# A change to a kernel

A Trainium2 kernel in raw Bass. Each change is traced through the code before it is run; then its result is given, and at the end why.

## The inputs

From the reference program:

~~~python
D_MODEL = 1024
BATCH = 1
SEQ = 256
DEPTH = 1
GRID_W = 64
CTX_LEN = 256
N_MIXERS = 2
A_HEADS = 4
A_DK = 128
A_DV = 256
N_DIR = 2
CHUNK = 64
D_FF = 2816
EPS = 1e-6
A_PROJ = 2 * A_HEADS * A_DK + A_HEADS * A_DV + D_MODEL + 2 * N_DIR * A_HEADS
N_A = sum(1 for i in range(DEPTH) if i % N_MIXERS == 0)
N_B = DEPTH - N_A
DEPTH_2 = 2
N_A_LAYERS = DEPTH_2 // 2
N_B_LAYERS = DEPTH_2 - N_A_LAYERS
N_SUBLAYERS = 3
GLA_HEADS = 4
GLA_DK = D_MODEL // 2 // GLA_HEADS
GLA_DV = D_MODEL // GLA_HEADS
GLA_GATE_RANK = 16
GLA_TAU = 16.0
GLA_CHUNK = 64
MLA_HEADS = 8
QK_NOPE = 128
QK_ROPE = 64
V_HEAD = 128
KV_LORA = 256
Q_LORA = 384
ROPE_THETA = 10000.0
Q_BLOCK = 128
MAX_POS_OFFSET = 1024
_drawn_inputs = setup_inputs
def setup_inputs(seed=0):
    out = dict(first_inputs(seed))
    for name, value in second_inputs(seed + 1).items():
        if name != "x":
            out[name + "_2"] = value
    return out
def setup_inputs(seed=0):
    import zlib
    import numpy as np
    out = dict(_drawn_inputs(seed))
    spreads = {}
    factors = {'g_ffn': 3.145,
     'a_head_gain': 5.197,
     'f_b_conv': 8.0,
     'kv_cond_b_2': 8.0,
     'mla_g_q_2': 3.983}
    for name, (base, spread) in spreads.items():
        noise = np.random.default_rng([zlib.crc32(name.encode()), seed]).standard_normal(out[name].shape)
        drawn = base * np.exp(spread * noise) if base else spread * noise
        out[name] = __import__('jax').numpy.asarray(drawn.astype(out[name].dtype))
    for name, factor in factors.items():
        out[name] = (out[name] * factor).astype(out[name].dtype)
    return out
~~~

## The kernel

This version passes the check below. Parts that the changes do not touch are left out, as marked.

~~~python
import concourse.bass as bass
from concourse import mybir
from contextlib import ExitStack
import numpy as np
D, SEQ, FF = 1024, 256, 2816
P = 128
DT = D // P
FT = FF // P
HEADS, DK, DV, CHUNK = 4, 128, 256, 64
MLA_HEADS, ROPE, Q_LORA = 8, 64, 384
EPS = 1e-6
TILES = 16
CW = TILES * P
FFN_CHUNKS = FT + FT // 2
C_LSTM = DT
C_FFN = [25, 58, 108, 141, 186]
# ... lines 17 to 19 left out
N_CHUNKS = C_FFN[-1] + FFN_CHUNKS
# ... lines 21 to 26 left out
FIRST_MODS = 16
# ... lines 28 to 30 left out
STAGES = ["lstm", "f0", "f1", "gla", "f2", "f3", "mla", "f4"]
NEXT = dict(zip(STAGES, ["f0", "f1", "gla", "f2", "f3", "mla", "f4", None]))
# ... lines 33 to 54 left out
def build(nc, w_stream, m_stream, w_gup, xT, ctxT, c_cols, c_row, c2_row, cols_d, const_d,
# ... lines 56 to 58 left out
    LN_EXP = "natural_log_exp_and_others"
    ctx = ExitStack()
    with ctx:
# ... lines 62 to 72 left out
        mring = sb("mring", [P, 2, D])
        X = sb("X", [P, 2, D])
# ... lines 75 to 77 left out
        cb = sb("cb", [P, D])
# ... lines 79 to 106 left out
        mrow = at("mrow", 4, [4, FIRST_MODS * P])
# ... lines 108 to 111 left out
        gfin = at("gfin", 0, [P, D])
        GU = at("GU", 0, [P, 2, 2, SEQ])
        XN = at("XN", 4, [P, D])
# ... lines 115 to 131 left out
        GV = at("GV", 24, [P, 2, D])
# ... lines 133 to 140 left out
        VM = at("VM", 8, [P, 2, D])
# ... lines 142 to 163 left out
        banks = ctx.enter_context(nc.psum_tensor("bank", [P, 8, 512], f32))
        bank = [banks[:, b] for b in range(8)]
# ... lines 166 to 175 left out
        s_hi, s_lo, s_pe = sem("chunk_rounded"), sem("chunk_rest"), sem("chunk_used")
# ... lines 177 to 182 left out
        units, units_ahead = [0], {}
# ... lines 184 to 193 left out
        def act_split(act, c):
# ... lines 195 to 197 left out
            if c >= HI_SLOTS:
                act.wait_ge(s_pe, c - HI_SLOTS + 1)
            nc.scalar.activation(w_hi(c, 0, CW), raw[:, c % RAW_SLOTS], ACT.Copy).then_inc(s_hi, 1)
        def dve_split(dve, c):
            if c >= N_CHUNKS:
                return
            units_ahead[c] = units[0]
            dve.wait_ge(s_hi, c + 1)
            nc.vector.tensor_tensor(w_lo(c, 0, CW), raw[:, c % RAW_SLOTS], w_hi(c, 0, CW).bitcast(f32),
                                    ALU.subtract).then_inc(s_lo, 1)
# ... lines 208 to 231 left out
        def pe_pair(pe, c, bk, hi=hhi, lo=hlo, last=True, wait=None, between=None):
# ... lines 233 to 240 left out
            if last:
                ins.then_inc(s_pe, 1)
        def pe_first_chunks(pe, u0, parts):
            for k in range(DT):
                pe.wait_ge(s_h, u0 + k + 1)
                for c, b, tiles in parts:
# ... lines 247 to 249 left out
                    if k == DT - 1:
                        ins.then_inc(s_pe, 1)
        def pe_wide(pe, c, k0, outs, his, los):
# ... lines 253 to 257 left out
            ins.then_inc(s_pe, 1)
# ... lines 259 to 262 left out
        def out_ready(stage, t, h):
            i = 2 * t + h
            return (s_pe, OUT_LAST[stage] + 1) if i == 3 else (s_yb, 3 * STAGES.index(stage) + i + 1)
        def tok(buf, k, t):
            return buf[:, k, t * P:(t + 1) * P]
        def pe_out_chunk(pe, c, k0, hi, lo, first, fourth=None):
            for g in range(2):
                for t, h in GROUPS:
                    if fourth is not None and (t, h, g) == (1, 1, 0):
                        pe.wait_ge(*fourth)
                    ins = mm3w(out_bank(t, h), c, g * D + h * 512, tok(hi, k0 + g, t), tok(lo, k0 + g, t),
                               first and g == 0)
            ins.then_inc(s_pe, 1)
        TAIL = [(i, n) for i in range(4) for n in range(2)]
        HEAD_TAIL = [(0, 0), (1, 0), (2, 0), (0, 1), (1, 1), (2, 1), (3, 0), (3, 1)]
        def pe_out_last(pe, c0, k0, hi, lo, order=TAIL, first=lambda: None, second=lambda: None, mid=None):
            for i, n in order:
# ... lines 280 to 284 left out
                for g in range(2):
# ... lines 286 to 288 left out
                    ins = mm3w(out_bank(t, h), c0 + n, g * D + h * 512, tok(hi, k, t), tok(lo, k, t), False)
                if i == 3:
                    ins.then_inc(s_pe, 1)
# ... lines 292 to 295 left out
        N_X1, N_CTX, N_GHEAD, N_KVL, N_QL = 0, 1, 2, 6, 7
        def sq(n):
            return SQF if n < N_KVL else SQL
        def act_squares(act, n, src, wait=None, table=True):
            if table:
                act.preload_act_table_set(LN_EXP)
# ... lines 302 to 315 left out
        def act_rstd(act, n, dim):
            act.wait_ge(s_stat, n + 1)
            if n:
                act.wait_ge(s_rstd, n)
            nc.scalar.activation(lnt[:], bank[7][:, (n % 2) * SEQ:(n % 2 + 1) * SEQ], ACT.Ln, bias=eps[:, 0:1],
                                 scale=1.0 / dim).then_inc(s_ln, 1)
            act.wait_ge(s_ln, n + 1)
            nc.scalar.activation(rstd[:, n % 2], lnt[:], ACT.Exp, scale=-0.5).then_inc(s_rstd, 1)
# ... lines 324 to 339 left out
        for _name in ("x1", "ctx", "f0", "f1", "gla", "f2", "f3", "kv", "mla", "f4"):
            MODULATED[_name] = _n
            _n += 8 if _name in ("x1", "ctx") else 4 if _name == "kv" else 10
        def dve_modulate(dve, n, A, sh, stage, src, hi=hhi, lo=hlo):
# ... lines 344 to 357 left out
        def act_modulate(act, sh, stage, hi=hhi):
# ... lines 359 to 363 left out
        for _name in ("x1", "ctx", "lstm_y", "f0", "f1", "gla", "gla_y", "f2", "f3", "kv", "mla", "mla_y", "f4"):
# ... lines 365 to 379 left out
        PRE = {"f0": (24, 32, 2), "f1": (M_COND[0], M_COND[0] + 8, 3), "gla": (M_COND[0] + 24, M_COND[0] + 32, 4),
# ... lines 381 to 383 left out
        POST_COEF = {"f1": 10, "gla": 11, "f2": 12, "f3": 13, "mla": 14, "f4": 15}
# ... lines 385 to 388 left out
        OUT_LAST = {"lstm": C_LSTM + 16, "gla": C_GLA + 16, "mla": C_MLA_OUT + 3}
        for _f in range(5):
            OUT_LAST[f"f{_f}"] = C_FFN[_f] + FFN_CHUNKS - 1
# ... lines 392 to 420 left out
        def dve_half(dve, n):
# ... lines 422 to 426 left out
            nc.vector.tensor_scalar(uu[:, n:n + 1], ss[:, n, 0:1], 1.0 / D, EPS, ALU.mult, ALU.add).then_inc(s_uu, 1)
        def act_row_rstd(act, n, src, wait, out=False, between=None):
# ... lines 429 to 443 left out
            alink(act, nc.scalar.activation(rl[:, n:n + 1], ss[:, n, 1:2], ACT.Ln, bias=uu[:, n:n + 1], scale=1.0 / D))
            nc.scalar.activation(rr[:, n:n + 1], rl[:, n:n + 1], ACT.Exp, scale=-0.5).then_inc(s_rr, 1)
        def act_boundary(act, stage):
            pre = NEXT[stage]
            act.preload_act_table_set(LN_EXP)
# ... lines 449 to 615 left out
        def mods(dve, n):
            for _ in range(n):
                dve_mod_unit(dve, units[0])
                units[0] += 1
        def dve_mod_bias(dve, a, b):
            dve.wait_ge(s_mused, b - FIRST_MODS)
            link(dve, nc.vector.tensor_tensor(mod[:, a:b], mod[:, a:b], cols[:, a:b], ALU.add))
# ... lines 623 to 626 left out
        def dve_gate_coef(dve, stage):
            if stage in PLAIN:
                a = 16 if stage == "lstm" else 40
                dve.wait_ge(s_mused, a + 8 - FIRST_MODS)
                nc.vector.tensor_tensor(mod[:, a:a + 8], mod[:, a:a + 8], cols[:, a:a + 8], ALU.add).then_inc(s_cgo, 1)
                return
            layer, sub, w = {"f1": (0, 0, 0.5), "gla": (0, 1, 1.0), "f2": (0, 2, 0.5),
                             "f3": (1, 0, 0.5), "mla": (1, 1, 1.0), "f4": (1, 2, 0.5)}[stage]
            a = M_COND[layer] + (3 * sub + 2) * DT
            nc.vector.scalar_tensor_tensor(out=coef[:, POST_COEF[stage]], in0=mod[:, a:a + DT], scalar=w,
                                           in1=ng(layer, sub, 1), op0=ALU.mult, op1=ALU.mult).then_inc(s_cgo, 1)
        def dve_pre_coef(dve, pre):
# ... lines 639 to 643 left out
            else:
                layer, sub = {"f1": (0, 0), "gla": (0, 1), "f2": (0, 2), "f3": (1, 0), "mla": (1, 1), "f4": (1, 2)}[pre]
# ... lines 646 to 661 left out
        def pe_ffn(pe, f):
            c0, name = C_FFN[f], f"f{f}"
            pe.wait_ge(s_lo, c0 + 2)
            for t in range(2):
                for k in range(DT):
                    pe.wait_ge(s_h, second_ready(name, k) if t else first_ready(name, k))
                    ins = mm3p(bank[4 + t][:], c0, k, tok(hhi, k, t), tok(hlo, k, t), k == 0)
                    if t and k == DT - 1:
                        ins.then_inc(s_pe, 2)
# ... lines 671 to 684 left out
            for t in range(2, FT):
# ... lines 686 to 701 left out
                ins.then_inc(s_pe, 1)
# ... lines 703 to 725 left out
            else:
                pe_out_last(pe, c0 + FT + last, 2 * last, hid_hi, hid_lo, mid=lambda: pe_turn_out(pe, 0))
                pe_turn_out(pe, 1)
        def conv_columns(t):
            return [cols[:, COL[n][0] + t:COL[n][0] + t + 1] for n in ("cw0", "cw1", "cw2", "cb")]
        def act_ffn(act, f, rows=lambda t: None, after=()):
            c0, after = C_FFN[f], dict(after)
            act_split(act, c0 + 2)
            act.wait_ge(s_fill, f + 1)
            nc.scalar.activation(TW[:, 0], bank[4][:], ACT.Copy).then_inc(s_ub, 1)
            if f == 3:
                for b in range(2):
                    act_scaled(act, "kv", 0, range(4 * b, 4 * b + 4))
            act_split(act, c0 + 3)
            act.wait_ge(s_pe, c0 + 2)
            nc.scalar.activation(TW[:, 1], bank[5][:], ACT.Copy).then_inc(s_ub, 1)
            if f == 3:
                for b in range(2):
                    act_scaled(act, "kv", 1, range(4 * b, 4 * b + 4))
            act_split(act, c0 + 4)
            act_split(act, c0 + 5)
            if f == 0:
                act.wait_ge(s_c2, 16)
                nc.scalar.activation(cb2, cb2, ACT.Silu).then_inc(s_cb, 1)
            for t in range(FT):
                if t < 2:
                    act.wait_ge(s_ft, f + 1)
                    gate = up_bank(t)[:, 0:SEQ]
                else:
                    b, gate = up_pair(t), GU[:, t % 2, 0]
                    act.wait_ge(s_pe, c0 + t + 1)
                    if t >= 4:
                        act.wait_ge(s_prod, FT * f + t - 1)
                    nc.scalar.activation(GU[:, t % 2], banks[:, b:b + 2, SEQ:], ACT.Copy).then_inc(s_part, 1)
                    act_split(act, c0 + t + 4)
                    act.wait_ge(s_add, ADDS * f + t - 1)
                if f == 0:
                    w = conv_columns(t)
                    nc.scalar.activation(CG, gate, ACT.Identity, bias=w[3], scale=w[1]).then_inc(s_cstep, 1)
                    act.wait_ge(s_conv, t + 1)
                    gate = CG
                nc.scalar.activation(SG[:, t % 3], gate, ACT.Silu).then_inc(s_silu, 1)
                act.wait_ge(s_prod, FT * f + t + 1)
                nc.scalar.activation(hid_hi[:, t], T[:, t % 3], ACT.Copy).then_inc(s_hidhi, 1)
                rows(t)
            for d in range(FT // 2 - 1):
                if d < FT // 2 - 2:
                    act_split(act, c0 + FT + d + 4)
                if d == 2:
                    act_gate_row(act, f"f{f}", (4, 5))
                if d == 3 and f == 0:
                    act.wait_ge(s_gft, 1)
                    for h in range(2):
                        nc.scalar.activation(gfin[:, h * 512:(h + 1) * 512], bank[6 + h][:], ACT.Copy)\
                            .then_inc(s_gfin, 1)
                if d in after:
# ... lines 782 to 788 stand in the diff
                dve.wait_ge(s_hidhi, FT * f + t + 1)
                nc.vector.tensor_tensor(hid_lo[:, t], T[:, t % 3], hid_hi[:, t].bitcast(f32),
                                        ALU.subtract).then_inc(s_hid, 1)
            for t in range(FT):
                for c in (2, 3, 4, 5) if t == 0 else () if t <= 2 else (t + 3,):
                    dve_split(dve, c0 + c)
                    if f == 3 and c < 4:
                        for b in range(2):
                            dve_kv_piece(dve, c - 2, b)
                if t < 2:
                    gate, value = up_bank(t)[:, 0:SEQ], up_bank(t)[:, SEQ:]
                else:
                    b, (gate, value) = up_pair(t), (GU[:, t % 2, m] for m in range(2))
                    dve.wait_ge(s_part, ADDS * f + t - 1)
                    nc.vector.tensor_tensor(GU[:, t % 2], GU[:, t % 2], banks[:, b:b + 2, 0:SEQ], ALU.add)\
                        .then_inc(s_add, 1)
                    mods(dve, min(UP_UNITS[f][t], 1))
                if f == 0:
                    w = conv_columns(t)
                    dve.wait_ge(s_cstep, 2 * t + 1)
                    if t >= 2:
                        dve.wait_ge(s_add, t - 1)
                    nc.vector.scalar_tensor_tensor(out=CG[:, 64:256], in0=gate[:, 0:192], scalar=w[0], in1=CG[:, 64:256],
                                                   op0=ALU.mult, op1=ALU.add).then_inc(s_cstep, 1)
                    dve.wait_ge(s_cstep, 2 * t + 2)
                    nc.vector.scalar_tensor_tensor(out=CG[:, 0:192], in0=gate[:, 64:256], scalar=w[2], in1=CG[:, 0:192],
                                                   op0=ALU.mult, op1=ALU.add).then_inc(s_conv, 1)
                if t:
                    rest(t - 1)
                dve.wait_ge(s_silu, FT * f + t + 1)
                if t == 0:
                    dve.wait_ge(s_h, U["kv"] + 4 if f == 3 else U[f"f{f}"] + 11)
                if FT * f + t > 2:
                    dve.wait_ge(s_hid, FT * f + t - 2)
                if t >= 2:
                    dve.wait_ge(s_add, ADDS * f + t - 1)
                nc.vector.tensor_tensor(T[:, t % 3], SG[:, t % 3], value, ALU.mult).then_inc(s_prod, 1)
                mods(dve, UP_UNITS[f][t] if t < 2 else max(UP_UNITS[f][t] - 1, 0))
                after_up(t)
            rest(FT - 1)
            for d in range(FT // 2):
                if d < FT // 2 - 1:
                    dve_split(dve, c0 + FT + d + 3)
                mods(dve, DOWN_UNITS[f][d])
                if d in after:
                    after[d]()
        s_in = [sem(f"inputs_loaded{j}") for j in range(8)]
        s_gup, s_c2 = sem("gla_gate_weights_loaded"), sem("second_c_loaded")
        s_out = sem("output_stored")
        s_bc = sem("decay_rows_broadcast")
        s_scol, s_c4h, s_c4 = sem("c_silu"), sem("c_rounded"), sem("c_split")
        s_mrow, s_mT, s_mm0 = sem("first_mods_rows"), sem("first_mods_columns"), sem("first_mods_read")
        s_xt, s_xc = sem("x_tokens_transposed"), sem("x_tokens_copied")
        s_cb = sem("c_rows_silu")
        s_eps = sem("eps_set")
        s_qk, s_vb = sem("qk_bank_read"), sem("v_bank_read")
# ... lines 845 to 859 left out
        def pe_lstm(pe):
            c = C_LSTM
            pe.wait_ge(s_c4, 1)
            for k in range(DT):
                if k == 4:
                    pe.wait_ge(s_in[6], 16)
                    pe_stat(pe, N_X1)
# ... lines 867 to 870 left out
                ins.then_inc(s_pe, 1)
            pe.wait_ge(s_mrow, 4)
            for m in range(FIRST_MODS):
                ins = nc.tensor.transpose(bank[4][:, 4 * m:4 * m + 4], mrow[:, m * P:(m + 1) * P], ident[0:4, 0:4])
# ... lines 875 to 897 left out
            ins.then_inc(s_pe, 1)
# ... lines 899 to 953 left out
            pe.wait_ge(s_in[5], 16)
            pe.wait_ge(s_gd, 1)
            pe.wait_ge(s_vb, 4)
            rows(0)
            for st in range(4):
                ins = nc.tensor.transpose(bank[1][:, st * 36:(st + 1) * 36], ut[:, st * P:(st + 1) * P],
                                          ident[0:36, 0:36])
            for t in range(2):
                ins = nc.tensor.transpose(bank[1][:, (4 + t) * 36:(5 + t) * 36], th[:, t * P:(t + 1) * P],
                                          ident[0:36, 0:36])
            ins.then_inc(s_uT, 1)
            values(3)
            pe.wait_ge(s_uc, 1)
            scores(0)
            output_gate(0)
            rows(1)
            output_gate(1)
            scores(1)
            pe.wait_ge(s_vb, 8)
            head_rows(0, 0)
            head_rows(0, 1)
            output_gate(2)
            rows(2)
            scores(2)
            head_rows(1, 0)
            head_rows(1, 1)
            rows(3)
            output_gate(3)
            scores(3)
            head_rows(2, 0)
            head_rows(2, 1)
            pe.wait_ge(s_os, 4)
            turn_head(0)
            head_rows(3, 0)
            turn_head(1)
            head_rows(3, 1)
            turn_head(2)
            out_chunk(0)
            turn_head(3)
            out_chunk(1)
            pe.wait_ge(s_y1, 2 * HEADS)
            pe_gate_row(pe, "lstm", (5, 6))
            pe_out_last(pe, c + 15, 4, hhi, hlo, HEAD_TAIL, lambda: out_chunk(2), lambda: out_chunk(3))
        def act_lstm(act):
            c = C_LSTM
            act.wait_ge(s_in[0], 16)
            nc.scalar.activation(scol[:], ccol[:], ACT.Silu).then_inc(s_scol, 1)
            act.wait_ge(s_scol, 1)
            act.wait_ge(s_eps, 1)
            for n in range(2):
                nc.scalar.activation(c4[:, :, 2 * n:2 * n + 1], scol[:, :, n:n + 1], ACT.Copy).then_inc(s_c4h, 1)
            for j in range(4):
                act_split(act, j)
            act_squares(act, N_X1, lambda j: XF[:, j], lambda j: (s_in[3], 16), False)
            act_split(act, 4)
# ... lines 1009 to 1021 stand in the diff
            act_split(act, c + 3)
            act_rstd(act, N_CTX, D)
            act_modulate(act, lambda j: modc[:, j:j + 1], "ctx", chi)
            act.wait_ge(s_xt, 1)
            for t in range(2):
                nc.scalar.activation(xrow(t, 1), out_bank(t, 1), ACT.Copy).then_inc(s_xc, 1)
            act.wait_ge(s_in[4], 16)
            nc.scalar.activation(cb[:], cb[:], ACT.Silu).then_inc(s_cb, 1)
            act.preload_act_table_set(LN_EXP)
            def values_read(half):
                act.wait_ge(s_pe, c + 7 + 2 * half)
                for b in (1, 3):
                    nc.scalar.activation(V[:, b, 2 * half:2 * half + 2, 0:DV],
                                         bank[b + 4 * half][:].rearrange("p (h v) -> p h v", h=2), ACT.Copy)\
                        .then_inc(s_vb, 1)
            for j in range(9):
                if j > 1:
                    act_split(act, c + j + 2)
                if j == 6:
                    values_read(0)
                if j == 4:
                    act.wait_ge(s_gr, 1)
                    alink(act, nc.scalar.activation(ga[:], gf[:], ACT.Abs))
                    alink(act, nc.scalar.activation(ga[:], ga[:], ACT.Exp, scale=-1.0))
                    nc.scalar.activation(ga[:], ga[:], ACT.Ln, bias=1.0).then_inc(s_ga, 1)
                if j == 6:
                    act.wait_ge(s_gr, 2)
                    nc.scalar.activation(gb[:], ga[:], ACT.Exp, scale=-1.0).then_inc(s_ga, 1)
            def decay(h, d):
                e = EF[h % 2]
                act.wait_ge(s_arg, 4 * h + 4)
                if h >= 2:
                    act.wait_ge(s_num, 2 * h - 2)
                for st in range(2):
                    nc.scalar.activation(e[:, d, st], bank[2][:, d * SEQ:(d + 1) * SEQ], ACT.Exp,
                                         bias=uc[:, st, 32 * d + h:32 * d + h + 1]).then_inc(s_e, 1)
                nc.scalar.activation(e[:, d, 2:4], e[:, d, 2:4], ACT.Exp).then_inc(s_e, 1)
            def gate_read(j):
                act.wait_ge(s_pe, c + 9 + j + 1)
                nc.scalar.activation(flat(OS[:, 2 * j:2 * j + 2]), bank[3][:], ACT.Copy).then_inc(s_os, 1)
            def first_direction(h, t):
                u = 2 * h + t
                act.wait_ge(s_rc, u + 1)
                if h:
                    act.wait_ge(s_yn, u - 1)
                nc.scalar.activation(YA[:, t], row_bank(t, 0)[:, 0:DV], ACT.Identity,
                                     scale=den[:, u, 0:1]).then_inc(s_y0, 1)
            def rows_rstd(h, t):
                u = 2 * h + t
                act.wait_ge(s_y1, u + 1)
                alink(act, nc.scalar.activation(junk[:, t * DV:(t + 1) * DV], YA[:, t], ACT.Square,
                                                accum_out=yr[:, u, 0:1]))
                alink(act, nc.scalar.activation(yr[:, u, 1:2], yr[:, u, 0:1], ACT.Ln, bias=eps[:, 0:1],
                                                scale=1.0 / DV))
                nc.scalar.activation(yr[:, u, 2:3], yr[:, u, 1:2], ACT.Exp, scale=-0.5).then_inc(s_yr, 1)
# ... lines 1077 to 1080 left out
            act.wait_ge(s_uc, 1)
            decay(0, 1)
            decay(0, 0)
            values_read(1)
            act_split(act, c + 11)
            gate_read(0)
            decay(1, 1)
            decay(1, 0)
            act_split(act, c + 12)
            gate_read(1)
            first_direction(0, 0)
            first_direction(0, 1)
            rows_rstd(0, 0)
            rows_rstd(0, 1)
            act_split(act, c + 13)
            gate_read(2)
            decay(2, 1)
            decay(2, 0)
            act_split(act, c + 14)
            first_direction(1, 0)
            first_direction(1, 1)
            rows_rstd(1, 0)
            rows_rstd(1, 1)
            act_split(act, c + 15)
            decay(3, 1)
            decay(3, 0)
            gate_read(3)
            act.wait_ge(s_os, 4)
            nc.scalar.activation(OS[:], OS[:], ACT.Sigmoid).then_inc(s_sg, 1)
            act.preload_act_table_set(LN_EXP)
            first_direction(2, 0)
            first_direction(2, 1)
            round_head(0)
            rows_rstd(2, 0)
            rows_rstd(2, 1)
            first_direction(3, 0)
            act_split(act, c + 16)
            round_head(1)
            first_direction(3, 1)
            round_head(2)
            rows_rstd(3, 0)
            rows_rstd(3, 1)
            act_split(act, c + 17)
            act.wait_ge(s_arg, 4 * HEADS)
            act_gate_row(act, "lstm", (5, 6))
            round_head(HEADS - 1)
            act_split(act, c + 18)
        def dve_lstm(dve):
            c = C_LSTM
            nc.vector.memset(eps[:], EPS)
            nc.vector.memset(c4[:].bitcast(f32), 0.0).then_inc(s_eps, 1)
            nc.vector.memset(gi[:], 0.0)
            nc.vector.memset(ut[:], 0.0)
            nc.vector.memset(mt[:], 0.0)
            nc.vector.memset(th[:], 0.0)
# ... lines 1136 to 1143 stand in the diff
                                    bank[4][:, 0:4 * FIRST_MODS].rearrange("p (m t) -> p m t", t=2), AX.X, ALU.add)\
                .then_inc(s_mm0, 1)
            dve.wait_ge(s_mm0, 1)
            pm = CG[:, 0:2 * FIRST_MODS].rearrange("p (m t) -> p t m", t=2)
            nc.vector.tensor_tensor(modc[:], pm[:, 1], cols[:, 0:FIRST_MODS], ALU.add)
            link(dve, nc.vector.tensor_tensor(mod[:, 0:FIRST_MODS], pm[:, 0], cols[:, 0:FIRST_MODS], ALU.add))
            dve_coef_pre(dve, 1, 8, col("g_mix", 0, 8))
            dve_modulate(dve, N_X1, cq(1), mcol(0), "x1", XF)
            dve_coef_pre(dve, 0, 8, col("g_mix", 0, 8), modc)
            dve_split(dve, c + 2)
            dve_split(dve, c + 3)
            for j in range(2):
                dve.wait_ge(s_pe, c + j + 1)
                nc.vector.tensor_copy(flat(Q[:, 2 * j:2 * j + 2]), bank[4 + j][:]).then_inc(s_qk, 1)
            dve_modulate(dve, N_CTX, cq(0), lambda j: modc[:, j:j + 1], "ctx", XC, chi, clo)
            nc.vector.memset(gf[:], 0.0)
            dve.wait_ge(s_xt, 1)
            for t in range(2):
                nc.vector.tensor_copy(xrow(t, 0), out_bank(t, 0)).then_inc(s_xc, 1)
            two = lambda x: x.rearrange("p (a b) -> p a b", a=2)
            dve_split(dve, c + 4)
            dve.wait_ge(s_pe, c + 3)
            link(dve, nc.vector.tensor_scalar(g_all[:], bank[7][:], col("b_gate"), None, ALU.add))
            nc.vector.tensor_copy(gi[0:4], g_all[0:4])
            nc.vector.tensor_copy(two(gi[32:36]), two(g_all[32:36])[:, :, ::-1])
            nc.vector.tensor_copy(gf[0:4], g_all[64:68])
            nc.vector.tensor_copy(two(gf[32:36]), two(g_all[96:100])[:, :, ::-1]).then_inc(s_gr, 1)
            mods(dve, 2)
            for j in range(2):
                dve_split(dve, c + 3 + j + 2)
                dve.wait_ge(s_pe, c + 3 + j + 1)
                for n in range(2):
                    a = 2 + 2 * j + n
                    nc.vector.tensor_scalar(K[:, 2 * j:2 * j + 2, (1 - n) * SEQ:(2 - n) * SEQ],
                                            bank[4 + a % 3][:].rearrange("p (m t) -> p m t", m=2),
                                            DK ** -0.5, None, ALU.mult).then_inc(s_qk, 1)
                mods(dve, 2)
            dve.wait_ge(s_ga, 1)
            link(dve, nc.vector.scalar_tensor_tensor(out=gf[:], in0=gf[:], scalar=0.0, in1=ga[:], op0=ALU.min,
                                                     op1=ALU.subtract))
            link(dve, nc.vector.tensor_tensor_scan(g_all[0:36], ones[0:36, 0:1].to_broadcast([36, 512]), gf[:], 0.0,
                                                   ALU.mult, ALU.add))
            link(dve, nc.vector.tensor_tensor(gi[:], gi[:], g_all[0:36], ALU.subtract))
            link(dve, nc.vector.tensor_tensor_scan(gf[:], gi[:], gi[:], 0.0, ALU.max, ALU.max))
            nc.vector.tensor_tensor(ga[:], gf[:], g_all[0:36], ALU.add).then_inc(s_gr, 1)
            nc.vector.tensor_copy(ut[0:4], gi[0:4])
            nc.vector.tensor_copy(two(ut[32:36]), two(gi[32:36])[:, :, ::-1])
            nc.vector.tensor_scalar(mt[0:4], gf[0:4, SEQ:], -1.0, None, ALU.mult)
            nc.vector.tensor_scalar(mt[32:36], gf[32:36, SEQ:][:, ::-1], -1.0, None, ALU.mult)
            mods(dve, 2)
            dve_split(dve, c + 7)
            mods(dve, 2)
            dve_split(dve, c + 8)
            dve.wait_ge(s_ga, 2)
            nc.vector.tensor_copy(th[0:4], gb[0:4, SEQ:])
            nc.vector.tensor_copy(th[32:36], gb[32:36, SEQ:][:, ::-1]).then_inc(s_gd, 1)
            mods(dve, 2)
            def values_read(half):
                if half == 0:
                    nc.vector.memset(V[:, :, :, DV:], 1.0)
                dve.wait_ge(s_pe, c + 7 + 2 * half)
# ... lines 1205 to 1208 left out
            mods(dve, 2)
            dve_split(dve, c + 9)
            dve.wait_ge(s_uT, 1)
            nc.vector.tensor_copy(flat(uc[:]), bank[1][:, 0:216]).then_inc(s_uc, 1)
            mods(dve, 2)
            dve_split(dve, c + 10)
# ... lines 1215 to 1267 left out
                    nc.vector.tensor_tensor(hlo[:, j], T[:, j % 4], hhi[:, j].bitcast(f32), ALU.subtract)\
                        .then_inc(s_h, 1)
            dve.wait_ge(s_in[5], 16)
            exponents(0)
            mods(dve, 2)
            dve_gate_coef(dve, "lstm")
            values_read(1)
            dve_split(dve, c + 11)
            weighted(0)
            mods(dve, 1)
            exponents(1)
            mods(dve, 1)
            weighted(1)
            invert(0, 0)
            directions(0, 0)
            invert(0, 1)
            directions(0, 1)
            dve_split(dve, c + 12)
            normalise(0, 0)
            normalise(0, 1)
            mods(dve, 1)
            exponents(2)
            mods(dve, 1)
            weighted(2)
            invert(1, 0)
            directions(1, 0)
            invert(1, 1)
            directions(1, 1)
            exponents(3)
            normalise(1, 0)
            normalise(1, 1)
            dve_split(dve, c + 13)
            mods(dve, 1)
            weighted(3)
            invert(2, 0)
            mods(dve, 1)
            directions(2, 0)
            invert(2, 1)
            directions(2, 1)
            gated(0)
            invert(3, 0)
            rest_head(0)
            gated(1)
            normalise(2, 0)
            normalise(2, 1)
            directions(3, 0)
            invert(3, 1)
            gated(2)
            directions(3, 1)
            rest_head(1)
            dve_split(dve, c + 14)
            normalise(3, 0)
            normalise(3, 1)
            rest_head(2)
            dve_split(dve, c + 15)
            gated(HEADS - 1)
# ... lines 1324 to 1330 stand in the diff
            dve_split(dve, c + 18)
        def pe_swiglu(pe, f):
            pe_ffn(pe, f)
        def act_swiglu(act, f):
            stage = f"f{f}"
            def rows(t):
                if f == 3 and t == 1:
                    act.dma_start(CG.bitcast(i32), pos_d.partition_broadcast(P)).then_inc(s_pos, 16)
# ... lines 1339 to 1352 stand in the diff
                    return
                bias(dve, f)
# ... lines 1355 to 1362 stand in the diff
            dve_ffn(dve, f, gates, after)
            dve_boundary(dve, stage)
        s_vf = sem("gla_first_values")
        s_gb, s_z, s_zr = sem("gla_bank_read"), sem("gate_products"), sem("gate_products_read")
        s_gln, s_gsc, s_gex = sem("gla_gate_ln"), sem("gla_gate_scan"), sem("gla_gate_exp")
        s_qkd, s_gvb, s_r = sem("gla_qk_decayed"), sem("gla_v_bank_read"), sem("gla_r_bank_read")
        s_att, s_attr, s_kut = sem("gla_scores"), sem("gla_scores_read"), sem("gla_keys_transposed_read")
        s_upd, s_st, s_o = sem("gla_updates"), sem("gla_states"), sem("gla_head_output")
        def upd(n):
            return bank[2 + n % 2][:, (n // 2) * DV:(n // 2 + 1) * DV]
        def gla_bank(h):
            return bank[(5, 6)[h % 2]]
        def pe_gla(pe):
            c = C_GLA
            pe.wait_ge(s_lo, c + 2)
            for t in range(2):
                for k in range(DT):
                    pe.wait_ge(s_h, second_ready("gla", k) if t else first_ready("gla", k))
                    ins = mm3w(bank[4 + t][:], c + k // 4, (k % 4) * 512, tok(hhi, k, t), tok(hlo, k, t), k == 0)
                    if t and k % 4 == 3:
                        ins.then_inc(s_pe, 1)
                    if t == 0 and k == DT - 2:
                        pe_pre(pe, "gla", 1)
                if t == 0:
                    ins.then_inc(s_vf, 1)
            pe.wait_ge(s_lo, c + 3)
            for k in range(DT):
                ins = mm3(bank[6][:, 0:SEQ], c + 2, k, hhi[:, k], hlo[:, k], k == 0)
            ins.then_inc(s_pe, 1)
            pe_pair(pe, c + 3, 7)
            pe.wait_ge(s_gb, 1)
            pe.wait_ge(s_gvb, 2)
            pe.wait_ge(s_gup, 16)
            for h in range(HEADS):
                ins = mm(bank[4 + h // 2][:, (h % 2) * SEQ:(h % 2 + 1) * SEQ], wgu[:, h * DK:(h + 1) * DK], glow[:],
                         h % 2 == 0)
            ins.then_inc(s_z, 1)
            pe_pair(pe, c + 4, 6)
            pe.wait_ge(s_gb, 2)
            pe_pair(pe, c + 5, 7)
            pe.wait_ge(s_zr, 2)
            pe_pair(pe, c + 6, 4)
            his = [lambda k, t=t: tok(hhi, k, t) for t in range(2)]
            los = [lambda k, t=t: tok(hlo, k, t) for t in range(2)]
            for j in range(2):
                pe_wide(pe, c + 7 + j, 4 * j, [bank[2][:], bank[3][:]], his, los)
            def gate(j):
                if j >= 2:
                    pe.wait_ge(s_r, j - 1)
                pe_pair(pe, c + 9 + j, (6, 4)[j % 2])
            def scores(h):
                if h:
                    pe.wait_ge(s_attr, h)
                    pe.wait_ge(s_kut, h)
                for t in range(2):
# ... lines 1418 to 1477 left out
            pe_gate_row(pe, "gla", (4, 5))
# ... lines 1479 to 1481 left out
        def act_gla(act):
            c = C_GLA
            act.wait_ge(s_pe, c)
# ... lines 1485 to 1489 left out
            act.wait_ge(s_pe, c + 2)
# ... lines 1491 to 1515 left out
            def gate_read(j):
                act.wait_ge(s_pe, c + 9 + j + 1)
# ... lines 1518 to 1535 left out
            for h in range(HEADS):
# ... lines 1537 to 1539 left out
                act_rstd(act, N_GHEAD + h, DV)
# ... lines 1541 to 1545 left out
            act_gate_row(act, "gla", (4, 5))
            act_split(act, c + 18)
            act_boundary(act, "gla")
        def dve_gla(dve):
            c = C_GLA
            dve_gate_coef(dve, "gla")
            for j in range(2, 4):
                dve_split(dve, c + j)
            def read(j):
                dve_split(dve, c + 4 + j)
                dve.wait_ge(s_pe, c + 3 + j)
# ... lines 1557 to 1563 left out
                if j:
                    mods(dve, 1)
# ... lines 1566 to 1585 left out
            dve_split(dve, c + 9)
            mods(dve, 1)
            dve.wait_ge(s_pe, c + 9)
            for t in range(2):
                nc.vector.tensor_copy(GV[:, t, 512:], bank[2 + t][:]).then_inc(s_gvb, 1)
            mods(dve, 1)
            dve_split(dve, c + 10)
# ... lines 1593 to 1627 left out
            dve_split(dve, c + 11)
            mods(dve, 1)
            states(0)
            dve_split(dve, c + 12)
            mods(dve, 1)
            masked(1)
            dve_split(dve, c + 13)
            mods(dve, 1)
            states(1)
            dve_split(dve, c + 14)
# ... lines 1638 to 1643 left out
            dve_split(dve, c + 15)
            mods(dve, 2)
            finish_head(2)
            finish_head(3)
            dve_split(dve, c + 16)
            mods(dve, 1)
            for j in range(17, 19):
                dve_split(dve, c + j)
            bias(dve, "gla")
            dve_pre_coef(dve, "f2")
            dve_boundary(dve, "gla")
# ... lines 1655 to 1717 left out
        def pe_kv(pe):
# ... lines 1719 to 1730 left out
            ins.then_inc(s_pe, 1)
# ... lines 1732 to 1735 left out
            for n, (t, half, b) in enumerate(VALUE_BANKS):
# ... lines 1737 to 1742 left out
                for k in range(2):
                    ins = mm3w(bank[b][:], VALUES, k * D + half * 512, tok(lhi, k, t), tok(llo, k, t), k == 0)
            ins.then_inc(s_pe, 1)
        def act_kv(act):
            act_split(act, DQ)
            act_squares(act, N_KVL, lambda j: halves(4)[j], lambda j: (s_pe, LATENT + 1), False)
            act_split(act, KEYS)
            act_rstd(act, N_KVL, 256)
# ... lines 1751 to 1753 left out
            act.wait_ge(s_pe, KEYS + 1)
# ... lines 1755 to 1757 left out
            act_rstd(act, N_QL, Q_LORA)
            act_latent(act, 2, 3, qhi)
            act_split(act, UQ1)
            act.wait_ge(s_pe, VALUES + 1)
            for t, half, b in VALUE_BANKS[1::2]:
                nc.scalar.activation(VM[:, t, half * 512:(half + 1) * 512], bank[b][:], ACT.Copy).then_inc(s_vm, 1)
        def dve_kv(dve):
            dve_split(dve, DQ)
            dve_latent(dve, 0, 2, N_KVL, "g_kv", halves(4))
            dve_split(dve, KEYS)
            dve_gate_coef(dve, "mla")
            dve_split(dve, VALUES)
            dve_split(dve, DQ_UQ)
            dve.wait_ge(s_cs, 1)
            dve.wait_ge(s_pe, ROPE_K + 1)
            dve_rope(dve, KR[:, 0], KR[:, 1], *halves(5), s_kr)
            dve.wait_ge(s_pe, KEYS + 1)
# ... lines 1775 to 1782 left out
            dve_split(dve, UQ1)
            dve.wait_ge(s_pe, VALUES + 1)
# ... lines 1785 to 1788 left out
        def pe_mla(pe):
# ... lines 1790 to 1793 left out
            for j, s0, count in ((DQ_UQ, 8, 2), (UQ1, 0, 5), (UQ2, 0, 5)):
# ... lines 1795 to 1801 left out
                ins.then_inc(s_pe, 1)
# ... lines 1803 to 1851 left out
        def act_mla(act):
            c = C_MLA_OUT
            act_split(act, UQ2)
            for b in range(4):
                if b < 2:
                    act_split(act, c + b)
                act.wait_ge(s_pe, (UQ2 if b else UQ1) + 1)
# ... lines 1859 to 1884 left out
        def dve_mla(dve):
            c = C_MLA_OUT
            dve_split(dve, UQ2)
            dve.wait_ge(s_pe, UQ1 + 1)
            dve_rope(dve, QR[:, 0], QR[:, 1], *[bank[b][:].rearrange("p (g t) -> p g t", g=2) for b in (6, 7)], s_qr)
            for j in range(2):
                dve_split(dve, c + j)
# ... lines 1892 to 1922 left out
            mods(dve, 2)
            for j in range(2, 6):
                dve_split(dve, c + j)
                mods(dve, 1)
            bias(dve, 4)
            dve_pre_coef(dve, "f4")
            dve_boundary(dve, "mla")
        def pe_rest(pe):
            pe_swiglu(pe, 1)
            pe_gla(pe)
            pe_swiglu(pe, 2)
            pe_swiglu(pe, 3)
            pe_kv(pe)
            pe_mla(pe)
            pe_swiglu(pe, 4)
        def act_rest(act):
            act_swiglu(act, 1)
            act_gla(act)
            act_swiglu(act, 2)
            act_swiglu(act, 3)
            act_kv(act)
            act_mla(act)
            act_swiglu(act, 4)
        def dve_rest(dve):
            dve_swiglu(dve, 1)
            dve_gla(dve)
            dve_swiglu(dve, 2)
            dve_swiglu(dve, 3)
            dve_kv(dve)
            dve_mla(dve)
            dve_swiglu(dve, 4)
        @block.tensor
        def _(pe):
            pe_lstm(pe)
            pe_pre(pe, "f0", 0)
            pe_swiglu(pe, 0)
            pe_rest(pe)
        @block.scalar
        def _(act):
            act_lstm(act)
            act_boundary(act, "lstm")
            act_swiglu(act, 0)
            act_rest(act)
        @block.vector
        def _(dve):
            dve_lstm(dve)
            dve_boundary(dve, "lstm")
            dve_swiglu(dve, 0)
            dve_rest(dve)
        @block.sync
        def _(sp):
            sp.dma_start(ccol[:], c_cols).then_inc(s_in[0], 16)
            unit = [0]
            def rows(n):
                for u in range(unit[0], min(n, N_UNITS)):
                    if unit_ahead(u) is not None:
                        sp.wait_ge(s_mused, unit_ahead(u) + 1)
                    sp.dma_start(unit_row(u), m_stream[u]).then_inc(s_mod[unit_slot(u)], 16)
                    unit[0] = u + 1
            def chunks(a, b):
                for c in range(a, b):
# ... lines 1984 to 1990 stand in the diff
            sp.dma_start(con[:, 0:2 * P], const_d[:, 0:2 * P]).then_inc(s_in[6], 16)
            chunks(4, 6)
            sp.dma_start(cols[:], cols_d).then_inc(s_in[1], 16)
            chunks(6, 10)
            sp.dma_start(XC[:], ctxT).then_inc(s_in[2], 16)
            chunks(10, 12)
            sp.dma_start(con[:, 2 * P:], const_d[:, 2 * P:]).then_inc(s_in[5], 16)
            chunks(12, N_CHUNKS)
            rows(N_UNITS)
            for t in range(2):
                for b in range(2):
                    sp.wait_ge(s_fo, 2 * t + 2)
                    sp.dma_start(out_d[:, 4 * b:4 * b + 4, t * P:(t + 1) * P],
                                 OUT[:, 4 * b:4 * b + 4, t * P:(t + 1) * P]).then_inc(s_out, 16)
            sp.wait_ge(s_out, 64)
        @block.gpsimd
        def _(pool):
            pool.wait_ge(s_lo, C_LSTM + 1)
            pool.dma_start(cb[:], c_row.partition_broadcast(P)).then_inc(s_in[4], 16)
            pool.wait_ge(s_bc, HEADS)
            pool.dma_start(cb2, c2_row.partition_broadcast(P)).then_inc(s_c2, 16)
def _feature_cols(a):
    import numpy as np
    return np.asarray(a).reshape(-1, P).T
def _tiles(w):
    k, m = w.shape
    return w.reshape(k // P, P, m // P, P).transpose(1, 2, 0, 3)
def _by_output(w):
    return _tiles(w).reshape(P, -1, CW).transpose(1, 0, 2)
def _by_input(w):
    return _tiles(w).transpose(0, 2, 1, 3).reshape(P, -1, CW).transpose(1, 0, 2)
def _wide(w):
    k, m = w.shape
    return w.reshape(k // P, P, m // 512, 512).transpose(1, 2, 0, 3).reshape(P, -1, CW).transpose(1, 0, 2)
def _up_pairs(w):
    k = w.shape[0]
    t = _tiles(w).reshape(P, 2, FT, k // P, P)
    return t.transpose(0, 2, 1, 3, 4).reshape(P, FT, CW).transpose(1, 0, 2)
def _padded(a, width):
    import numpy as np
    out = np.zeros(a.shape[:-1] + (width,), a.dtype)
    out[..., :a.shape[-1]] = a
    return out
def _constants():
    import numpy as np
    con = np.zeros((P, N_CONST), np.float32)
    def put(name, a):
        at, w = CON[name]
        con[:a.shape[0], at:at + w] = a.reshape(a.shape[0], -1)
    put("ident", np.eye(P, dtype=np.float32))
    put("ones", np.ones((P, P), np.float32))
    sel = np.zeros((36, 8, P), np.float32)
    for d in range(2):
        for h in range(4):
            sel[32 * d + h, d * 4 + h] = 1
# ... lines 2046 to 2059 left out
def kernel(**inputs):
# ... lines 2061 to 2066 left out
    wg = np.zeros((D, P), np.float32)
# ... lines 2068 to 2082 left out
    stream = [w_mod[:, :FIRST_MODS * P].reshape(DT, P, CW), _by_output(w_in[:, :512]),
# ... lines 2084 to 2091 left out
              kv_b[:, :, 1].reshape(2, P, D).transpose(1, 0, 2).reshape(1, P, CW),
# ... lines 2093 to 2108 left out
    data = {
        "w_stream": w_stream, "m_stream": rows.reshape(-1, P, D), "w_gup": v["gla_w_gate_up_2"][0],
        "xT": features(v["x"]), "ctxT": features(v["ctx"]),
        "c_cols": np.stack([_feature_cols(v["c"]), _feature_cols(v["c_ctx"])], axis=2),
        "c_row": v["c"].reshape(D), "c2_row": v["c_2"].reshape(D), "cols_d": cols, "const_d": _constants(),
# ... lines 2114 to 2125 left out
    return np.ascontiguousarray(np.asarray(y).transpose(2, 1, 0)).reshape(1, SEQ, D)
~~~

## The check

Each version is built for the chip and then run in the instruction-level simulator with its race detector on. The run must end, and the outputs must be finite and agree with the reference within bounds. A version can fail by a data race, a semaphore race, a deadlock, NaN or inf, wrong values, a read of memory that it has not written, or a refusal by the build. The simulator fills memory that was never written with NaN and refuses most reads of bytes that still belong to an earlier tile.

## Change 1, to the kernel above

~~~diff
--- before.py
+++ after.py
@@ -782,7 +782,7 @@
                     after[d]()
         UP_UNITS = [[2, 1, 1, 0, 1] + [1, 0, 1, 1, 0] * 3 + [1, 0], [2, 1] + [1] * 20, [2, 1] + [1] * 20,
                     [2, 1] + [1] * 20, [0] + [1] * 8 + [0] * 13]
-        DOWN_UNITS = [[2, 1, 2, 1, 2, 1, 2, 2, 2, 0, 0]] + [[2, 1, 2, 1, 2, 1, 2, 1, 1, 0, 0]] * 3 + [[0] * 11]
+        DOWN_UNITS = [[1] * 9 + [0, 0]] + [[2] * 7 + [1, 1, 0, 0]] * 3 + [[0] * 11]
         def dve_ffn(dve, f, after_up=lambda t: None, after=()):
             c0, after = C_FFN[f], dict(after)
             def rest(t):
@@ -1009,13 +1009,13 @@
             act_split(act, 5)
             act_split(act, 6)
             act_split(act, 7)
-            act.preload_act_table_set(LN_EXP)
-            act_rstd(act, N_X1, D)
             act_split(act, c)
             act_split(act, c + 1)
             act.wait_ge(s_pe, 8)
-            for g in range(4):
+            for g in range(2):
                 nc.scalar.activation(mrow[:, g * 512:(g + 1) * 512], bank[g][0:4], ACT.Copy).then_inc(s_mrow, 1)
+            act.preload_act_table_set(LN_EXP)
+            act_rstd(act, N_X1, D)
             act_modulate(act, mcol(0), "x1")
             act_split(act, c + 2)
             act_squares(act, N_CTX, lambda j: XC[:, j], lambda j: (s_in[2], 16), False)
@@ -1136,8 +1136,12 @@
             dve.wait_ge(s_c4h, 2)
             nc.vector.tensor_tensor(c4[:, :, 1:4:2], scol[:], c4[:, :, 0:4:2].bitcast(f32), ALU.subtract)\
                 .then_inc(s_c4, 1)
-            for j in range(c + 2):
+            for j in range(c + 1):
                 dve_split(dve, j)
+            dve.wait_ge(s_pe, 8)
+            for g in range(2, 4):
+                nc.vector.tensor_copy(mrow[:, g * 512:(g + 1) * 512], bank[g][0:4]).then_inc(s_mrow, 1)
+            dve_split(dve, c + 1)
             dve.wait_ge(s_in[1], 16)
             dve.wait_ge(s_mT, 1)
             nc.vector.tensor_reduce(CG[:, 0:2 * FIRST_MODS],
@@ -1324,7 +1328,6 @@
             mods(dve, 1)
             rest_head(HEADS - 1)
             dve_split(dve, c + 16)
-            mods(dve, 3)
             dve_mod_bias(dve, 24, 40)
             dve_pre_coef(dve, "f0")
             dve_split(dve, c + 17)
@@ -1339,14 +1342,14 @@
             act_ffn(act, f, rows, {7: lambda: act_cos_sin(act)} if f == 3 else ())
             act_boundary(act, stage)
         def bias(dve, stage):
-            a, b = {0: (48, 72), 1: (72, 96), "gla": (96, 120), 2: (120, 152), 3: (160, 184), 4: (184, 200)}[stage]
+            a, b = {0: (48, 64), 1: (72, 96), "gla": (96, 112), 2: (120, 152), 3: (160, 184), 4: (184, 200)}[stage]
             dve_mod_bias(dve, a, b)
         def dve_swiglu(dve, f):
             stage = f"f{f}"
             def gates(t):
-                if (f, t) in ((0, 4), (3, 4), (4, 9)):
+                if (f, t) in ((0, 9), (1, 9), (2, 9), (3, 4), (4, 9)):
                     if f:
-                        dve_mod_bias(dve, *((152, 160) if f == 3 else (200, 208)))
+                        dve_mod_bias(dve, *{1: (64, 72), 2: (112, 120), 3: (152, 160), 4: (200, 208)}[f])
                     dve_gate_coef(dve, stage)
             def coefs():
                 if f == 4:
@@ -1355,8 +1358,6 @@
                 dve_pre_coef(dve, NEXT[stage])
                 if f == 2:
                     dve_pre_coef(dve, "kv")
-            if f in (1, 2):
-                dve_gate_coef(dve, stage)
             after = {FT // 2 - 2: coefs}
             if f == 3:
                 after.update({0: lambda: dve_angles(dve, 0), 1: lambda: dve_angles(dve, 1)})
@@ -1984,7 +1985,8 @@
                     if c >= RAW_SLOTS:
                         sp.wait_ge(s_pe, c - RAW_SLOTS + 1)
                     sp.dma_start(raw[:, c % RAW_SLOTS], w_stream[STREAM[c]]).then_inc(s_raw[c % RAW_SLOTS], 16)
-                    ahead = units_ahead[c - 2] if c > DT + 3 else -2
+                    within = any(f + 7 <= c < f + FFN_CHUNKS + 2 for f in C_FFN)
+                    ahead = units_ahead[c - (1 if within else 2)] if c > DT + 3 else -2
                     rows(ahead + (3 if ahead >= COND_UNITS else 2))
             chunks(0, 4)
             sp.dma_start(XF[:], xT).then_inc(s_in[3], 16)
~~~

### Trace

1. Hunks in order.
 - DOWN_UNITS: f0 falls from 15 to 9 units, f1 to f3 rise from 13 to 16 each.
 - act_lstm: ACT copies banks 0 and 1 to `mrow` instead of 0 to 3; `preload_act_table_set` and `act_rstd(N_X1)` move after these copies.
 - dve_lstm: DVE splits 0..8, waits `s_pe` 8, copies banks 2 and 3 to `mrow` with `s_mrow` increments, then splits 9.
 - dve_lstm end: `mods(dve, 3)` goes.
 - `bias`: (48,72) becomes (48,64), (96,120) becomes (96,112).
 - `gates`: f0 at t=9; f1 and f2 at t=9 with biases (64,72) and (112,120). The early `dve_gate_coef` for f1 and f2 goes.
 - SP: inside an FFN window `units_ahead[c-1]` replaces `units_ahead[c-2]`.

2. Unit total. Change: -3 (lstm), -6 (f0), +3+3+3 = 0, so every unit is still consumed by the end. `s_mused` waits count from column 16 (`b - FIRST_MODS`). Columns end at 208, so 192 units.

3. Does a `s_mused` wait now exceed what DVE has done before it? That would hang, as DVE makes the units itself. Printed lstm mods: 2+4+2+2+2+2+2 = 16, then 2 and seven of 1, giving 25 (28 before). `dve_mod_bias(24,40)` needs 24: met. f0 at t=9: UP is 5 for t=0..4, then 1+0+1+1+0 = 3, so 33; the gate needs 48-16 = 32: met. f0 at d=9: 25+15+9 = 49; (48,64) needs 48: met. f1 at t=9: 49+2+1+8 = 60; (64,72) needs 56: met. f1 at d=9: 49+23+16 = 88; (72,96) needs 80: met.

4. GLA. Call its mods, with any left-out ones before it, h. The old version needed 104 from 58+23+13+h = 94+h, so h is at least 10. New: 88+h, at least 98, against 96 for (96,112). f2 at t=9: 98+11 = 109 against 104. f2 at d=9: 98+39 = 137 against 136. All met.

5. f3 at t=4: (152,160) needs 144, and the supply is 88+h+39+6 = 133+h, so h must be at least 11. Is it? Printed GLA mods are 1 (c+9), 1 (GV), 1 each after c+11, c+12 and c+13, 2 after c+15 and 1 after c+16: 8. `read(j)` splits `c+4+j`, waits `c+3+j`, and adds one for `if j`. PE has four such pairs, c+3 to c+6, so j=0..3 gives 3 more: 11. The call loop and lines 1638 to 1643 are left out, and can only add. The count reaches 144; the printed shape supports it, though only just. f3 at d=9 needs 168 and has 127+h+39, at least 177.

6. Is each column biased exactly once and before use? 48-64, 64-72, 72-96, 96-112, 112-120, 120-152 tile without overlap. With M_COND[0]=48, f1 pre reads 48..64, the f1 gate 64..72, GLA pre 72..88, GLA gate 88..96, f2 pre 96..112, f2 gate 112..120. Each bias precedes its reader; `link` orders the bias add before `scalar_tensor_tensor` on DVE, which the Trainium skill's Vector page requires since its drain does not protect a same-engine read-after-write.

7. Could a later f1 or f2 gate starve PE or ACT? ACT's `act_gate_row` comes at d == 2, after every t. PE's place for it is left out, but f4 already makes its gate at t=9 in the same `pe_ffn`. The relative sequence of `s_cgo` increments among gate coefficients stays lstm, f0, f1, gla, f2.

8. `mrow` split. ACT writes columns 0..1023 from banks 0 and 1, DVE 1024..2047 from banks 2 and 3. The PSUM page says two engines on one bank and quadrant collide; here the banks differ. Both engines wait `s_pe` 8, and `pe.wait_ge(s_mrow, 4)` requires all four increments, whichever engine comes first, so no partial count is met early. The DVE read is fp32 from PSUM to SBUF on partitions 0..3: legal. Earlier ACT or PE use of that overlaid region lies behind `s_pe` 8, and later reuse was already behind PE's transposes, which now follow both writers.

9. Deadlock around that wait? Before it DVE splits 0..8, so PE can use chunks 0..7. `dve_split(8)` needs `s_hi` 9, from `act_split(c)`, which ACT issues before its own `s_pe` 8 wait. `act_split(c+1)` waits on its chunk's load and on PE use of an earlier chunk. PE between chunk 7 and the transposes needs nothing from chunk 9. Closed.

10. Moved `act_rstd(N_X1)`: it reads bank 7 columns 0..255, written by `pe_stat` at k=4. It still precedes `act_squares(N_CTX)`, so PE's context statistic in bank 7 remains ordered after it. The preload still precedes the Ln. `dve_modulate` follows `s_mT` and its rstd wait, and nothing ACT needs before the rstd comes from it.

11. SP lookahead: can a row wait block SP ahead of a chunk needed to satisfy it? At chunk c inside a window, once `units_ahead[c-1]` is at least COND_UNITS, rows below `units_ahead[c-1]+3` are issued (before that, below `units_ahead[c-1]+2`). With three slots row u needs u-3 consumed, so units below `units_ahead[c-1]`, all before `dve_split(c-1)`. In UP, `act_split(c0+t+4)` and `dve_split(c0+t+3)` place ACT's possible stall on c+1 at trip c-3-c0, while DVE need only reach trip c-4-c0, whose inputs ACT already made. At c=c0+7: `units_ahead[c0+6]` is recorded at t=3 and the last row needs the unit of t=2. At c=c0+34: `units_ahead[c0+33]` belongs to d=8, while ACT stalls only at the next stage's c0+35. Closed. The slot count lines are left out; the `+3` after COND_UNITS matches three.

12. The reverse: can DVE wait for a row not issued? f1 down at d=6 wants units A+12 and A+13. Chunk c0+31 supplies below A+13, so A+13 follows chunk c0+32, which needs PE to have used chunk c0+32-RAW_SLOTS, already split. The c-1 index asks earlier than c-2 did: at f1 t=2 unit U0+3 now comes after chunk c0+7, formerly c0+8. f0 at t=1 likewise. Closed.

13. Weighing: no race or wrong column found. The riskiest new access is DVE's write of `mrow` from banks 2 and 3, closed by `dve.wait_ge(s_pe, 8)` and `pe.wait_ge(s_mrow, 4)`. The remaining doubt is a hang at f3 t=4, where the printed count reaches 144. A pass is forecast.

Verdict before the run: it passes the check (chance of passing: 82 in 100).

### Result

The version passed the check. It also gave the right result on a Trainium2 chip.

## Why change 1 passed

A near version deadlocked:

~~~text
DeadlockException: Deadlock detected!
simulate(): machine quiescent with 12 timeline(s) still parked — deadlock:
  Core 0: DVE waits for an instruction of its own.
  Core 0: DVE is stuck at I-11124 (TensorTensor, kernel.py:631): mod_used (Sem111) is 30 and must be >= 32. DVE I-11130 (TensorScalarPtr, kernel.py:613) would add 1, but comes 3 instructions after this wait, on the same engine; 161 more instructions would add to it.
[cut]
~~~

From that version to this one:

~~~diff
--- before.py
+++ after.py
@@ -1348,5 +1348,5 @@
             stage = f"f{f}"
             def gates(t):
-                if (f, t) in ((0, 4), (1, 9), (2, 9), (3, 4), (4, 9)):
+                if (f, t) in ((0, 9), (1, 9), (2, 9), (3, 4), (4, 9)):
                     if f:
                         dve_mod_bias(dve, *{1: (64, 72), 2: (112, 120), 3: (152, 160), 4: (200, 208)}[f])
~~~

The place most likely to break is the f0 gate. `dve_gate_coef` first executes `dve.wait_ge(s_mused, a + 8 - FIRST_MODS)`, which is 40+8-16 = 32 for f0. Only DVE's own `mods` calls raise that count, and DVE runs its stream in order, so the units must precede the wait in the code. That rule comes from the code and the message.

With `mods(dve, 3)` gone, the printed LSTM part supplies 25. `UP_UNITS[0]` adds 2+1+1+0+1 = 5 by t=4 and 1+0+1+1+0 = 3 more by t=9. The call at `(0, 9)` therefore finds 33, one above the need.

The near version calls at `(0, 4)` and finds 25+5 = 30. Its message says exactly this: `mod_used` is 30, must be >= 32, and I-11130, which would add 1, comes 3 instructions later on DVE itself. The line that differs is the tuple `(0, 9)`. The kernel before the change could call at t=4 because the three extra units made 33.

The later gates and biases also hold: 60 against 56 for f1's gate and 88 against 80 for its bias. The `mrow` copies use different banks on ACT and DVE, and `pe.wait_ge(s_mrow, 4)` needs all four.

The trace in hindsight. The forecast was right. Step 3 decided it: 25 units, then 33 against 32 at f0's t=9; the message's 30 at t=4 confirms the 25.

Step 5 is false in "PE has four such pairs, c+3 to c+6, so j=0..3". `read(j)` waits for `s_pe` c+3+j, which chunk c+2+j supplies, so j=0..3 covers chunks c+2 to c+5. The calls of `read` are left out, so h = 11 was a guess. Step 13 repeats it in "the printed count reaches 144": the eight printed GLA units bring f3 at t=4 only to 141.

The pass settles that h is at least 11, since f3 at t=4 needs 144 and has 133+h. It also settles the doubt in steps 11 and 12 about the SP row lookahead, which rested on an unprinted slot count, for the simulated schedule and the chip run.

To carry over. When work units are moved between stages and the same engine waits on their count, recount the units issued before each such wait in program order, at every call site, including waits that the change moves.
